# A change to a kernel

A Trainium2 kernel in Tile for eight cores. Each change is traced through the code before it is run; then its result is given, and at the end why.

## The inputs

From the reference program:

~~~python
D_MODEL = 1024
BATCH = 1
SEQ = 256
DEPTH = 2
GRID_W = 64
CTX_LEN = 256
D_A = 1024
CONV_W = 3
B_HEADS = 16
B_HEAD = 64
D_B = B_HEADS * B_HEAD
R_W = 64
R_A = 64
R_G = 128
GN_EPS = 64e-5
C_HEADS = 16
C_KV = 4
C_GROUP = C_HEADS // C_KV
HEAD_DIM = 64
WINDOW = 128
ATT_BLOCK = 128
ATT_SCALE = HEAD_DIM ** -0.5
ROPE_THETA = 10000.0
NEG_INF = -1e30
D_FF = 2816
NORM_EPS = 1e-6
N_BRANCH = 3
IN_SPLITS = (D_A, D_A, D_A, 3 * D_B, 2 * R_W, 2 * R_A, R_G,
             C_HEADS * HEAD_DIM, C_KV * HEAD_DIM, C_KV * HEAD_DIM, N_BRANCH * D_MODEL)
N_IN = sum(IN_SPLITS)
kernel_name = "hybrid_conv_rwkv7_swa_diffusion_trunk"
_drawn_inputs = setup_float32
def setup_float32(seed: int = 0) -> dict:
    key = jax.random.key(0)
    ks = iter(jax.random.split(key, 40))
    f = jnp.float32
    L = DEPTH
    def nrm(shape, scale):
        return jax.random.normal(next(ks), shape, f) * scale
    def gain(shape):
        return 1.0 + nrm(shape, 0.05)
    return {
        'x': nrm((BATCH, SEQ, D_MODEL), 1.0),
        'c': nrm((BATCH, D_MODEL), 1.0),
        'ctx': nrm((BATCH, CTX_LEN, D_MODEL), 1.0),
        'c_ctx': nrm((D_MODEL,), 1.0),
        'ada_w': nrm((L, D_MODEL, 6 * D_MODEL), 0.5 * D_MODEL ** -0.5),
        'ada_b': nrm((L, 6 * D_MODEL), 0.02),
        'norm1_g': gain((L, D_MODEL)),
        'w_in': nrm((L, D_MODEL, N_IN), D_MODEL ** -0.5),
        'conv_a_w': nrm((L, CONV_W, D_A), CONV_W ** -0.5),
        'a_out_w': nrm((L, D_A, D_MODEL), D_A ** -0.5),
        'rwkv_mu': jax.random.uniform(next(ks), (L, 2, 3 * D_B), f, 0.0, 0.4),
        'rwkv_w0': jax.random.uniform(next(ks), (L, 2, D_B), f, -6.0, -1.0),
        'rwkv_w2': nrm((L, 2, R_W, D_B), 0.5 * R_W ** -0.5),
        'rwkv_a0': nrm((L, 2, D_B), 0.1),
        'rwkv_a2': nrm((L, 2, R_A, D_B), R_A ** -0.5),
        'rwkv_g2': nrm((L, R_G, D_B), R_G ** -0.5),
        'rwkv_k_k': 0.85 + nrm((L, D_B), 0.05),
        'rwkv_k_a': gain((L, D_B)),
        'rwkv_r_k': nrm((L, B_HEADS, B_HEAD), 0.1),
        'rwkv_ln_g': gain((L, D_B)),
        'rwkv_ln_b': nrm((L, D_B), 0.02),
        'rwkv_out_w': nrm((L, D_B, D_MODEL), D_B ** -0.5),
        'attn_sink': nrm((L, C_HEADS), 0.5),
        'attn_out_w': nrm((L, C_HEADS * HEAD_DIM, D_MODEL), (C_HEADS * HEAD_DIM) ** -0.5),
        'w_o': nrm((L, D_MODEL, D_MODEL), D_MODEL ** -0.5),
        'norm2_g': gain((L, D_MODEL)),
        'ffn_up': nrm((L, D_MODEL, 2 * D_FF), D_MODEL ** -0.5),
        'ffn_conv': nrm((L, CONV_W, 2 * D_FF), CONV_W ** -0.5),
        'ffn_down': nrm((L, D_FF, D_MODEL), D_FF ** -0.5),
        'final_norm_g': gain((D_MODEL,)),
    }
def setup_float32(seed=0):
    import zlib
    import numpy as np
    out = dict(_drawn_inputs(seed))
    spreads = {}
    factors = {'rwkv_w2': 8.0,
     'rwkv_a0': 8.0,
     'rwkv_k_k': 4.118,
     'rwkv_k_a': 4.099,
     'rwkv_ln_g': 8.0,
     'rwkv_ln_b': 8.0,
     'attn_sink': 64.0,
     'norm2_g': 2.758}
    for name, (base, spread) in spreads.items():
        noise = np.random.default_rng([zlib.crc32(name.encode()), seed]).standard_normal(out[name].shape)
        drawn = base * np.exp(spread * noise) if base else spread * noise
        out[name] = __import__('jax').numpy.asarray(drawn.astype(out[name].dtype))
    for name, factor in factors.items():
        out[name] = (out[name] * factor).astype(out[name].dtype)
    return out
def setup_inputs():
    return {k: jnp.asarray(v).astype(jnp.bfloat16) for k, v in setup_float32(0).items()}
~~~

## The kernel

This version passes the check below. Parts that the changes do not touch are left out, as marked.

~~~python
import numpy as np
import ml_dtypes
import concourse.bass as bass
from concourse import mybir
A = mybir.AluOpType
F = mybir.ActivationFunctionType
BF = mybir.dt.bfloat16
F32 = mybir.dt.float32
C8 = ("core_a", "core_b", "hbm")
RG = [list(range(8))]
A2A = "R p S f -> S p R f"
KAP = float(np.exp(-0.5) * 0.5)
NT = 256
NPR = 58
LEVELS = (2, 4, 8, 16, 32, 64)
def input_shard_spec():
    last3 = (None, None, C8)
    return {
        "conv_a_w": last3, "a_out_w": last3, "rwkv_out_w": last3, "attn_out_w": last3,
        "rwkv_w0": last3, "rwkv_a0": last3,
        "rwkv_w2": (None, None, None, C8), "rwkv_a2": (None, None, None, C8), "rwkv_g2": last3,
        "rwkv_k_k": (None, C8), "rwkv_k_a": (None, C8), "rwkv_r_k": (None, C8, None),
        "rwkv_ln_g": (None, C8), "rwkv_ln_b": (None, C8),
        "attn_sink": (None, C8), "ffn_down": (None, C8, None),
    }
def _consts():
# ... lines 27 to 32 left out
    def add(name, a):
        nonlocal n
        a = np.asarray(a, dtype=np.float32).reshape(128, -1)
        cols[name] = (n, a.shape[1])
        parts.append(a)
        n += a.shape[1]
    add("ident", np.eye(128))
    add("ones", np.ones((128, 128)))
    blk = (s // 64 == t // 64).astype(np.float32)
    add("bones", blk)
    add("center", np.eye(128) - blk / 64.0)
    add("bmean", blk / 64.0)
    add("bone2", np.stack([i < 64, i >= 64], 1))
    parts.append(None)
    add("identS", np.concatenate([np.eye(64), np.eye(64)], 0))
    for d in range(2):
        strict = (s < t) if d == 0 else (s > t)
        incl = (s <= t) if d == 0 else (s >= t)
        add(f"m4_{d}", np.concatenate([strict, incl], 1))
    for d in range(2):
        r, c = s, t
        m = ((r % 2 == 1) & (c == r - 1)) if d == 0 else ((r % 2 == 0) & (c == r + 1))
        add(f"m1_{d}", (m.astype(np.float32) + np.eye(128)).T)
    for d in range(2):
        for b in LEVELS:
            m = np.zeros((128, 64), np.float32)
            for p in range(64 // b):
                lo = p * 2 * b
                rows = slice(lo + b, lo + 2 * b) if d == 0 else slice(lo, lo + b)
                m[rows, p * b:(p + 1) * b] = 1.0
                c0 = lo if d == 0 else lo + b
                for j in range(b):
                    m[c0 + j, p * b + j] = 1.0
            add(f"mw_{d}_{b}", m)
    dup = np.zeros((128, 128), np.float32)
    for m_ in range(128):
        dup[m_ % 64, m_] = 1.0
    add("dup", dup)
    perm = np.zeros((128, 128), np.float32)
    for m_ in range(128):
        if (m_ // 16) % 2 == 0:
            perm[m_ + 16, m_] = -1.0
        else:
            perm[m_ - 16, m_] = 1.0
    add("perm", perm)
    dperm = np.zeros((128, 128), np.float32)
    for m_ in range(128):
        dperm[:, m_] = perm[:, m_ % 64]
    dperm[64:] = 0.0
    add("dperm", dperm)
    q, k = s, t
    add("am0", np.where(k <= q, 0.0, -1e30))
    add("am1", np.where(k >= q, 0.0, -1e30))
    cut = parts.index(None) if False else [i for i, a in enumerate(parts) if a is None][0]
    early = np.concatenate(parts[:cut], 1).astype(ml_dtypes.bfloat16)
    packed = np.concatenate(parts[cut + 1:], 1).astype(ml_dtypes.bfloat16)
    tok = np.arange(256)
    ch = np.arange(128) % 64
    inv = 10000.0 ** (-(ch % 16).astype(np.float64) / 16.0)
    pos = np.where((ch // 32)[:, None] == 0, (tok // 64)[None, :], (tok % 64)[None, :])
    ang = pos * inv[:, None]
    rope = np.concatenate([np.cos(ang), np.sin(ang)], 1).astype(np.float32)
    return (early, packed), cols, rope
def kernel(tc, ins, outs):
    nc = tc.nc
    V, S, G, T = nc.vector, nc.scalar, nc.gpsimd, nc.tensor
    packed, ccols, rope_np = _consts()
    out = outs[0]
    from contextlib import ExitStack
    with ExitStack() as es:
        P = es.enter_context(tc.sbuf_pool(name="persist", bufs=1))
        W = es.enter_context(tc.sbuf_pool(name="work", bufs=2))
        PS = es.enter_context(tc.psum_pool(name="psum", bufs=1))
        body = _Body(tc, nc, ins, out, P, W, PS, packed, ccols, rope_np)
        body.run()
def _seq(*gens):
    for g in gens:
        if g is not None:
            yield from g
def _weave(*gens):
    live = []
    for g in gens:
        live.append(list(g) if isinstance(g, tuple) else [g, 1, 0])
    while live:
        for e in list(live):
            if e[2] > 0:
                e[2] -= 1
                continue
            for _ in range(e[1]):
                try:
                    next(e[0])
                except StopIteration:
                    live.remove(e)
                    break
        yield
def _idle(n):
    for _ in range(n):
        yield
def _drain(g):
    for _ in g:
        pass
class _Body:
    def __init__(self, tc, nc, ins, out, P, W, PS, packed, ccols, rope_np):
        self.tc, self.nc, self.ins, self.out = tc, nc, ins, out
        self.P, self.W, self.PS = P, W, PS
        self.packed, self.ccols, self.rope_np = packed, ccols, rope_np
        self.evn = 0
        self.uid = 0
    def pt(self, shape, dt=BF, name="p"):
        self.uid += 1
        return self.P.tile(list(shape), dt, name=f"{name}{self.uid}", tag=f"{name}{self.uid}")
    def wt(self, shape, tag, dt=BF, bufs=2):
        self.uid += 1
        return self.W.tile(list(shape), dt, name=f"{tag}_{self.uid}", tag=tag, bufs=bufs)
    def ps(self, shape, tag="mm", dt=F32):
        self.uid += 1
        bufs = {"mm": 3, "rk": 5}[tag]
        return self.PS.tile(list(shape), dt, name=f"ps_{tag}_{self.uid}", tag=tag, bufs=bufs)
    def c(self, name):
        o, n = self.ccols[name]
        return self.cst[:, o:o + n]
    def evac(self, o, i, scale=None):
        nc = self.nc
        self.evn ^= 1
        if self.evn:
            if scale is None:
                nc.scalar.activation(o, i, F.Copy)
            else:
                nc.scalar.activation(o, i, F.Copy, scale=scale)
        else:
            if scale is None:
                nc.vector.tensor_copy(o, i)
            else:
                nc.vector.tensor_scalar(out=o, in0=i, scalar1=scale, scalar2=None, op0=A.mult)
    def mmk(self, o, pairs):
        n = len(pairs)
        for i, (l, r) in enumerate(pairs):
            self.nc.tensor.matmul(o, l, r, start=(i == 0), stop=(i == n - 1))
    def setup(self):
        nc, ins = self.nc, self.ins
        sy, sc, G = nc.sync, nc.scalar, nc.gpsimd
        V, S, T = nc.vector, nc.scalar, nc.tensor
        pid = sy.partition_id()
        self.pid = pid
        ce_d = nc.inline_tensor(self.packed[0], name="cearly")
        cst_d = nc.inline_tensor(self.packed[1], name="cpack")
        rope_d = nc.inline_tensor(self.rope_np, name="rope")
        ne = self.packed[0].shape[1]
        self.cst = self.pt([128, ne + self.packed[1].shape[1]], BF, "cst")
        self.rope = self.pt([128, 512], F32, "rope")
        rA = self.pt([16, 128], BF, "rowsA")
        rA2 = self.pt([28, 128], BF, "rowsA2")
        rows = self.pt([96, 128], BF, "rowsB")
        V.memset(rows[:], 0.0)
        def prow(eng, r0, src, t=None):
            t = rows if t is None else t
            eng.dma_start(out=t[r0:r0 + src.shape[0], 0:src.shape[-1]], in_=src)
        xt, xo = {}, {}
        for s in "cl":
            xt[s] = self.wt([128, 2, 1024], "gx", BF, 6)
        xo = self.wt([64, 1024], "xown", BF, 1)
        self.xt, self.xo = xt, xo
        self.ada = {0: {}, 1: {}}
        self.w = {0: {}, 1: {}}
        adat = self.wt([128, 2, 8, 128], "gx", BF, 6)
        self.xn = {s: self.wt([128, 2, 1024], "gx", BF, 6) for s in "cl"}
        sc.dma_start(out=self.cst[:, 0:ne], in_=ce_d[:])
        sc.dma_start(out=xt["c"][:], in_=ins["ctx"][0].rearrange("(t p) c -> p t c", p=128))
        prow(G, 0, ins["c"][0].rearrange("(r q) -> r q", q=128), rA)
        prow(G, 8, ins["c_ctx"][:].rearrange("(r q) -> r q", q=128), rA)
        prow(sc, 0, ins["norm1_g"].rearrange("l (r q) -> (l r) q", q=128), rA2)
        self.sink = self.pt([128, 2, 2], F32, "sink")
        G.dma_start(out=self.sink[:], in_=ins["attn_sink"][:, :].unsqueeze(0).broadcast_to([128, 2, 2]))
        prow(G, 18, ins["rwkv_w0"].rearrange("l d q -> (l d) q"))
        prow(G, 22, ins["rwkv_a0"].rearrange("l d q -> (l d) q"))
        prow(G, 26, ins["rwkv_k_k"][:, :])
        prow(G, 28, ins["rwkv_k_a"][:, :])
        prow(G, 30, ins["rwkv_r_k"].rearrange("l h k -> l (h k)"))
        prow(G, 32, ins["rwkv_ln_g"][:, :])
        prow(G, 34, ins["rwkv_ln_b"][:, :])
        prow(G, 0, ins["conv_a_w"].rearrange("l t q -> (l t) q"))
        prow(G, 36, ins["norm2_g"].rearrange("l (r q) -> (l r) q", q=128))
        prow(G, 88, ins["final_norm_g"][:].rearrange("(r q) -> r q", q=128))
        with self.tc.manual_schedule(engines={mybir.EngineType.SP}):
            prow(sy, 16, ins["ada_b"].rearrange("l (m q) -> (l m) q", q=1024)[:, bass.ds(pid * 128, 128)], rA2)
            wa = ins["ada_w"][0].rearrange("(k p) c -> p k c", p=128)
            for m in range(2):
                sy.dma_start(out=adat[:, m], in_=wa[:, :, bass.ds(pid * 128 + 1024 * m, 128)])
                self.ada[0][m] = adat[:, m]
            prow(sy, 6, ins["rwkv_mu"].rearrange("l j (e q) -> (l j e) q", q=1024)[:, bass.ds(pid * 128, 128)])
            for i, w in enumerate((128, 128, 96)):
                prow(sy, 52 + 12 * i, ins["ffn_conv"].rearrange("l t (h q) -> (l t h) q", q=2816)[:, bass.ds(pid * 352 + i * 128, w)])
            sy.dma_start(out=xt["l"][:], in_=ins["x"][0].rearrange("(t p) c -> p t c", p=128))
            self.load_w(0, 5)
        self.cst_d, self.rope_d, self.ne = cst_d, rope_d, ne
        self.rows = rows
        self.rA, self.rA2 = rA, rA2
        self.diag = {}
    def setup_late(self, gate):
        ins, sy, pid = self.ins, self.nc.sync, self.pid
        with self.tc.manual_schedule(engines={mybir.EngineType.SP}):
            self.load_w(0, 0, gate)
            self.load_w(0, 6)
            for i, nm in enumerate(("ctx", "x")):
                sy.dma_start(out=self.xo[32 * i:32 * i + 32, :], in_=ins[nm][0][bass.ds(pid * 32, 32), :])
            sy.dma_start(out=self.cst[:, self.ne:], in_=self.cst_d[:])
            sy.dma_start(out=self.rope[:], in_=self.rope_d[:])
            self.load_w(0, 1)
            self.load_ada(0, (2, 3, 4, 5))
            self.load_w(0, 2)
            self.load_w(0, 3)
    def silu_c(self):
        nc = self.nc
        V, S, T, G = nc.vector, nc.scalar, nc.tensor, nc.gpsimd
        rA = self.rA
        ident = self.c("ident")
        cps = self.ps([128, 16], "rk", BF)
        T.transpose(cps[:], rA[:], ident[0:16, 0:16])
        cpa = self.ps([128, 28], "rk", BF)
        T.transpose(cpa[:], self.rA2[:], ident[0:28, 0:28])
        cth = self.pt([128, 16], F32, "cth")
        S.activation(cth[:], cps[:, 0:16], F.Tanh, scale=0.5)
        ch2 = self.pt([128, 16], F32, "ch2")
        V.tensor_scalar(out=ch2[:], in0=cps[:, 0:16], scalar1=0.5, scalar2=None, op0=A.mult)
        self.sc = self.pt([128, 2, 8], BF, "scb")
        V.scalar_tensor_tensor(out=self.sc[:].rearrange("p v k -> p (v k)"), in0=cth[:], scalar=1.0, in1=ch2[:], op0=A.add, op1=A.mult)
        self.PA = self.pt([128, 28], F32, "PA")
        V.tensor_copy(self.PA[:], cpa[:])
        self.PT = self.pt([128, 96], F32, "PT")
        self.dvA = self.pt([128, 8], F32, "dvA")
        self.dvK = self.pt([128, 2, 2], F32, "dvK")
        self.dvG = self.pt([128, 6], F32, "dvG")
        self.dvM = self.pt([128, 2, 3], F32, "dvM")
        self.ones_f = self.pt([128, 128], F32, "onesf")
        G.memset(self.ones_f[:], 1.0)
    def params(self):
        nc = self.nc
        V, T = nc.vector, nc.tensor
        pps = self.ps([128, 96], "rk", BF)
        T.transpose(pps[:], self.rows[:], self.c("ident")[0:96, 0:96])
        pt = self.PT
        V.tensor_copy(pt[:], pps[:])
        self.ident2 = self.pt([128, 128], BF, "ident2")
        V.tensor_scalar(out=self.dvA[:], in0=pt[:, 18:26], scalar1=0.5, scalar2=None, op0=A.mult)
        V.tensor_scalar(out=self.dvK[:, 0, :], in0=pt[:, 28:30], scalar1=0.5, scalar2=None, op0=A.mult)
        V.tensor_scalar(out=self.dvK[:, 1, :], in0=pt[:, 28:30], scalar1=-0.5, scalar2=1.0, op0=A.mult, op1=A.add)
        V.tensor_scalar(out=self.dvG[:], in0=pt[:, 30:36], scalar1=0.5, scalar2=None, op0=A.mult)
        m = pt[:, 6:18].rearrange("p (l j e) -> p l j e", l=2, j=2)
        V.tensor_tensor(out=self.dvM[:], in0=m[:, :, 0, :], in1=m[:, :, 1, :], op=A.add)
        V.tensor_scalar(out=self.dvM[:], in0=self.dvM[:], scalar1=-1.0, scalar2=1.0, op0=A.mult, op1=A.add)
    def col(self, name, l, j=0):
        pt = self.PT
        i = {"w0": lambda: self.dvA[:, 2 * l + j:2 * l + j + 1], "a0": lambda: self.dvA[:, 4 + 2 * l + j:5 + 2 * l + j],
             "ka": lambda: self.dvK[:, 0, l:l + 1], "ka1": lambda: self.dvK[:, 1, l:l + 1],
             "rk": lambda: self.dvG[:, l:l + 1], "lng": lambda: self.dvG[:, 2 + l:3 + l], "lnb": lambda: self.dvG[:, 4 + l:5 + l],
             "kk": lambda: pt[:, 26 + l:27 + l],
             "n0": lambda: self.PA[:, 8 * l:8 + 8 * l], "n1": lambda: pt[:, 36 + 8 * l:44 + 8 * l],
             "adab": lambda: self.PA[:, 16 + 6 * l:22 + 6 * l], "fng": lambda: pt[:, 88:96],
             "conv": lambda: pt[:, 3 * l + j:3 * l + j + 1]}[name]
        return i()
    def after(self, region, src):
        if src is not None:
            self.nc.gpsimd.tensor_copy(region, src)
    def after3(self, big, gate):
        if gate is not None:
            self.nc.gpsimd.tensor_copy(big[0:1, :, 0, 0:1], gate.unsqueeze(1).to_broadcast([1, 3, 1]))
    def tail_warm(self, l, n):
        if l == 1:
            self.warm(n)
    def warm(self, n):
        p = self.ps([128, 512], "mm")
        for _ in range(n):
            self.nc.tensor.matmul(p[:], self.c("ident"), self.cst[:, 0:512], start=True, stop=True)
    def load_ada(self, l, ms, gate=None):
        wa = self.ins["ada_w"][l].rearrange("(k p) c -> p k c", p=128)
        for m in ms:
            if m % 2 == 0:
                self._ada_t = self.wt([128, 2, 8, 128], "gx", BF, 6)
            t = self._ada_t[:, m % 2]
            self.after(t[0:1, 0, 0:1], gate)
            self.nc.sync.dma_start(out=t, in_=wa[:, :, bass.ds(self.pid * 128 + 1024 * m, 128)])
            self.ada[l][m] = t
    def load_w(self, l, part, gate=None):
        nc, ins = self.nc, self.ins
        sy = nc.sync
        pid = self.pid
        kvh = pid // 2
        w = self.w[l]
        wi = ins["w_in"][l].rearrange("(k p) c -> p k c", p=128)
        def ld(nm, src, n, tag=None):
            w[nm] = self.wt([128, 8, n], tag or f"w{nm}", BF, 1)
            self.after(w[nm][0:1, 0, 0:1], gate)
            sy.dma_start(out=w[nm][:], in_=src)
        if part == 5 or part == 0 and l == 1:
            ld("lora", wi[:, :, 6144:6528], 384)
        if part == 0:
            for nm, key in (("w2", "rwkv_w2"), ("a2", "rwkv_a2")):
                w[nm] = self.wt([128, 128], f"w{nm}", BF, 1)
                self.after(w[nm][0:1, 0:1], gate)
                sy.dma_start(out=w[nm][:], in_=ins[key][l].rearrange("d r c -> (d r) c"))
            self.wbig = self.wt([128, 3, 8, 128], "wrkv", BF, 1)
        rkv = {0: ((1, "k"),), 6: ((0, "r"), (2, "v"))}.get(part, ())
        if part == 0 and l == 1:
            rkv = ((1, "k"), (0, "r"), (2, "v"))
        if rkv and l == 1:
            self.after3(self.wbig, gate)
        for j, nm in rkv:
            w[nm] = self.wbig[:, j]
            if l == 0:
                self.after(w[nm][0:1, 0, 0:1], gate)
            sy.dma_start(out=w[nm], in_=wi[:, :, bass.ds(pid * 128 + (3072 + 1024 * j), 128)])
        if part == 1:
            w["g2"] = self.wt([128, 128], "wg2", BF, 1)
            sy.dma_start(out=w["g2"][:], in_=ins["rwkv_g2"][l])
            kv = w["kv"] = self.wt([128, 8, 128], "wkv", BF, 1)
            if gate is not None:
                self.nc.gpsimd.tensor_copy(kv[0:1, 0, 0:128:64], gate.to_broadcast([1, 2]))
            sy.dma_start(out=kv[:, :, 0:64], in_=wi[:, :, bass.ds(kvh * 64 + 7552, 64)])
            sy.dma_start(out=kv[:, :, 64:128], in_=wi[:, :, bass.ds(kvh * 64 + 7808, 64)])
            ld("q", wi[:, :, bass.ds(pid * 128 + 6528, 128)], 128)
            w["sink"] = self.sink[:, l, :]
        if part == 4 or part == 1 and l == 0:
            big2 = self.wt([128, 3, 8, 128], "wA", BF, 1)
            self.after3(big2, gate)
            for j, nm in enumerate(("cb", "cc", "cx")):
                w[nm] = big2[:, j]
                sy.dma_start(out=w[nm], in_=wi[:, :, bass.ds(pid * 128 + 1024 * j, 128)])
            big3 = self.wt([128, 3, 8, 128], "wB", BF, 1)
            self.after3(big3, gate)
            for j, nm in enumerate(("ga", "gb", "gc")):
                w[nm] = big3[:, j]
                sy.dma_start(out=w[nm], in_=wi[:, :, bass.ds(pid * 128 + (8064 + 1024 * j), 128)])
        if part == 2:
            for nm, key in (("oa", "a_out_w"), ("oc", "attn_out_w"), ("ob", "rwkv_out_w")):
                ld(nm, ins[key][l].rearrange("(k p) c -> p k c", p=128), 128)
            w["wo"] = self.wt([128, 8, 1024], "wwo", BF, 1)
            self.after(w["wo"][0:1, 0, 0:1], gate)
            sy.dma_start(out=w["wo"][:], in_=ins["w_o"][l].rearrange("(k p) c -> p k c", p=128))
        if part == 3:
            fu = ins["ffn_up"][l].rearrange("(k p) c -> p k c", p=128)
            ld("fv", fu[:, :, bass.ds(pid * 352 + 2816, 352)], 352)
            ld("fg", fu[:, :, bass.ds(pid * 352, 352)], 352)
            w["fd"] = self.wt([128, 3, 1024], "wA", BF, 1)
            fd = ins["ffn_down"][l]
            sy.dma_start(out=w["fd"][:, 0:2, :], in_=fd[0:256].rearrange("(k p) c -> p k c", p=128))
            sy.dma_start(out=w["fd"][0:96, 2, :], in_=fd[256:352])
    def build_diags(self, l, names, eng, js=None, gate=None):
        ident = self.c("ident")
        pt = self.PT
        def mk(nm, cols_ap, n):
            t = self.diag.get((l, nm)) if js is not None else None
            if t is None:
                t = self.wt([128, n, 128], f"dg{nm}", BF, 1)
            if gate is not None:
                eng.tensor_copy(t[0:1, :, 0:1], gate.unsqueeze(1).to_broadcast([1, n, 1]))
            for j in js or range(n):
                eng.tensor_scalar(out=t[:, j, :], in0=ident, scalar1=cols_ap(j), scalar2=None, op0=A.mult)
            self.diag[(l, nm)] = t
        def mucol(j):
            sec, tap = j // 3, j % 3
            if tap == 1:
                return self.dvM[:, l, sec:sec + 1]
            i = 6 + l * 6 + (3 if tap == 2 else 0) + sec
            return pt[:, i:i + 1]
        for nm in names:
            if nm == "mu":
                mk("mu", mucol, 9)
            else:
                mk("conv", lambda j: self.col("conv", l, j), 3)
    def ffncol(self, l, half, i, tap):
        o = 52 + 12 * i + l * 6 + tap * 2 + half
        return self.PT[:, o:o + 1]
    def ada_stage(self, l, ms, split=False):
        nc = self.nc
        T, V = nc.tensor, nc.vector
        n = len(ms)
        m0 = ms[0]
        ap = self.ps([128, 2 * n], "rk")
        for i, m in enumerate(ms):
            for k in range(8):
                T.matmul(ap[:, 2 * i:2 * i + 2], self.ada[l][m][:, k, :], self.sc[:, :, k], start=(k == 0), stop=(k == 7))
        mine = self.pt([128, n, 2], F32, f"mmine{l}{m0}_")
        V.tensor_tensor(out=mine[:], in0=ap[:].rearrange("p (m v) -> p m v", v=2),
                        in1=self.col("adab", l)[:, m0:m0 + n].unsqueeze(2).to_broadcast([128, n, 2]), op=A.add)
        mods = self.pt([128, 8, n, 2], F32, f"mods{l}{m0}_")
        self.exchange(mods[:], mine[:], repeat="R p m v -> S p R m v", stream=None)
        self._ada = (l, ms, mods)
        if split:
            self.setup_late(mine[0:1, 0, 0:1])
        else:
            self.ada_recv()
    def ada_recv(self):
        V = self.nc.vector
        l, ms, mods = self._ada
        if not hasattr(self, "mod"):
            self.mod = {(a, b): {} for a in range(2) for b in "cl"}
        for v, s in ((0, "l"), (1, "c")):
            d = self.mod[(l, s)]
            for i, m in enumerate(ms):
                j = m // 3
                if l == 1 and s == "c" and j == 1:
                    continue
                if m % 3 == 0:
                    d[f"sh{j}"] = mods[:, :, i, v]
                elif m % 3 == 1:
                    gs = self.pt([128, 8], F32, f"gs{l}{s}{j}_")
                    V.scalar_tensor_tensor(out=gs[:], in0=mods[:, :, i, v], scalar=1.0, in1=self.col(f"n{j}", l), op0=A.add, op1=A.mult)
                    d[f"gs{j}"] = gs
                else:
                    if j == 0:
                        gh = self.pt([128, 8], F32, f"gh{l}{s}_")
                        V.tensor_scalar(out=gh[:], in0=mods[:, :, i, v], scalar1=0.5, scalar2=None, op0=A.mult)
                        d["g0"] = gh[:]
                    else:
                        d["g1"] = mods[:, :, i, v]
    def rsq(self, x, n, mul, eps, dt=BF, pn=128):
        V = self.nc.vector
        v = self.wt([pn, n], f"rqv{n}", F32, 3)
        V.tensor_scalar(out=v[:], in0=x, scalar1=mul, scalar2=eps, op0=A.mult, op1=A.add)
        I32 = mybir.dt.int32
        z = self.wt([pn, n], f"rqy{n}", F32, 6)
        V.tensor_scalar(out=z[:].bitcast(I32), in0=v[:].bitcast(I32), scalar1=-0.5, scalar2=float(0x5f11343f), op0=A.mult, op1=A.add)
        u = self.wt([pn, n], f"rqu{n}", F32, 4)
        V.tensor_tensor(out=u[:], in0=z[:], in1=z[:], op=A.mult)
        w = self.wt([pn, n], f"rqu{n}", F32, 4)
        V.tensor_tensor(out=w[:], in0=u[:], in1=v[:], op=A.mult)
        q = self.wt([pn, n], f"rqu{n}", F32, 4)
        V.scalar_tensor_tensor(out=q[:], in0=w[:], scalar=-2.25338966, in1=w[:], op0=A.add, op1=A.mult)
        y = self.wt([pn, n], f"rqo{n}{dt}", dt, 3)
        V.scalar_tensor_tensor(out=y[:], in0=q[:], scalar=2.28257592, in1=z[:], op0=A.add, op1=A.mult)
        return y
    def head_rsq(self, sq, eps, tag="mm", warm=False):
        T = self.nc.tensor
        p = self.ps([128, 4], "rk")
        for t in range(2):
            T.matmul(p[:, 2 * t:2 * t + 2], sq[:, t * 128:(t + 1) * 128], self.c("bone2"), start=True, stop=True)
        if warm:
            self.warm(3)
        y = self.rsq(p[:], 4, eps[0], eps[1])
        o = self.ps([128, NT], tag)
        for t in range(2):
            for hh in range(2):
                T.matmul(o[hh * 64:hh * 64 + 64, t * 128:(t + 1) * 128], y[:, 2 * t + hh:2 * t + hh + 1].to_broadcast([128, 64]), self.c("ident"), start=True, stop=True)
        return o
    def norm_sq(self, s):
        S, V = self.nc.scalar, self.nc.vector
        if s == "c":
            self.ss = {}
        ss = self.ss[s] = self.wt([128, 2], "ss", F32, 2)
        for t in range(2):
            x, o = self.xt[s][:, t, :], self.xn[s][:, t, :]
            if s == "c" and t == 1:
                V.tensor_tensor_reduce(out=o, in0=x, in1=x, scale=1.0, scalar=0.0, op0=A.mult, op1=A.add, accum_out=ss[:, t:t + 1])
            else:
                S.activation(o, x, F.Square, accum_out=ss[:, t:t + 1])
    def norm_first(self, s):
        nc = self.nc
        V, S, T = nc.vector, nc.scalar, nc.tensor
        ident = self.c("ident")
        xt = self.xt[s]
        xn = self.xn[s]
        rr = self.rsq(self.ss[s][:], 2, 1.0 / 1024, 1e-6, F32)
        for t in range(2):
            V.tensor_scalar(out=xn[:, t, :], in0=xt[:, t, :], scalar1=rr[:, t:t + 1], scalar2=None, op0=A.mult)
        tp = []
        for k in range(0, 8, 4):
            p = self.ps([128, 4, 256], "mm" if s == "c" else "rk", BF)
            for kk in range(4):
                for t in range(2):
                    T.transpose(p[:, kk, t * 128:(t + 1) * 128], xn[:, t, (k + kk) * 128:(k + kk + 1) * 128], ident)
            tp.append(p)
        return tp
    def res_first(self):
        nc = self.nc
        po = self.ps([128, 8, 64], "rk", BF)
        for k in range(8):
            nc.tensor.transpose(po[:, k, :], self.xo[:, k * 128:(k + 1) * 128], self.c("ident")[0:64, 0:64])
        self.xres = {}
        for i, s in enumerate("cl"):
            xf = self.wt([128, 8, 32], f"xr{s}", F32, 2)
            nc.vector.tensor_copy(xf[:], po[:, :, 32 * i:32 * i + 32])
            self.xres[s] = xf
    def mod_first(self, s, tp, hs):
        nc = self.nc
        m = self.mod[(0, s)]
        h = self.wt([128, 8, NT], "h", BF, 2)
        self.hl = getattr(self, "hl", {})
        for k in range(8):
            i = tp[k // 4][:, k % 4, :]
            if k % 2 == 0 or k == 3:
                nc.vector.tensor_scalar(out=h[:, k, :], in0=i, scalar1=m["gs0"][:, k:k + 1], scalar2=m["sh0"][:, k:k + 1], op0=A.mult, op1=A.add)
            else:
                nc.scalar.activation(h[:, k, :], i, F.Identity, scale=m["gs0"][:, k:k + 1], bias=m["sh0"][:, k:k + 1])
            if k % 2 == 1:
                yield
        hs[s] = [h[:, k, :] for k in range(8)]
    def sumsq_rstd(self, x2, dt, warm=False):
        nc = self.nc
        sq = self.wt([128, 8, 32], "s", BF, 11)
        nc.scalar.activation(sq[:], x2[:], F.Square)
        pc = self.ps([32, 1], "mm")
        if warm:
            self.warm(3)
        self.mmk(pc[:], [(sq[:, k, :], self.c("ones")[:, 0:1]) for k in range(8)])
        if warm:
            self.warm(3)
        return self.rsq(pc[:], 1, 1.0 / 1024, 1e-6, dt, 32)
    def norm_mod(self, l, s, j, hs):
        nc = self.nc
        V, S, T, G = nc.vector, nc.scalar, nc.tensor, nc.gpsimd
        m = self.mod[(l, s)]
        x2 = self.xres[s]
        y = self.sumsq_rstd(x2, BF, j == 1 and (l == 1 or True))
        bc = lambda c: c.unsqueeze(2).to_broadcast([128, 8, 32])
        xg = self.wt([128, 8, 32], "sf", F32, 4)
        G.tensor_tensor(out=xg[:], in0=x2[:], in1=bc(m[f"gs{j}"][:]), op=A.mult)
        yield
        p = self.ps([128, 32], "mm")
        T.matmul(p[:], y[:, 0:1].to_broadcast([32, 128]), self.c("ident")[0:32, 0:32], start=True, stop=True)
        hx = self.wt([128, 8, 32], "sf", F32, 4)
        V.tensor_tensor(out=hx[:], in0=xg[:], in1=p[:].unsqueeze(1).to_broadcast([128, 8, 32]), op=A.mult)
        ho = self.wt([128, 8, 32], "s", BF, 11)
        V.tensor_tensor(out=ho[:], in0=hx[:], in1=bc(m[f"sh{j}"]), op=A.add)
        h = self.wt([128, 8, NT], "h", BF, 2)
        self.exchange(h[:], ho[:].rearrange("p k t -> p (k t)"), repeat="R p f -> S p R f", stream=s)
        hv = h[:].rearrange("p r (k t) -> p r k t", k=8)
        hs[s] = [hv[:, :, k, :] for k in range(8)]
        if j == 1:
            self.tail_warm(l, 7)
        yield from _idle(8)
    def proj(self, w, h, c0=0, cn=128):
        p = self.ps([cn, NT], "mm")
        self.mmk(p[:], [(w[:, k, c0:c0 + cn], h[k]) for k in range(8)])
        return p
    def tconv(self, dg, j0, x, w=128, tag="mm"):
        T = self.nc.tensor
        p = self.ps([w, NT], tag)
        T.matmul(p[:], dg[0:w, j0 + 1, 0:w], x[:], start=True, stop=False)
        T.matmul(p[:, 1:NT], dg[0:w, j0, 0:w], x[:, 0:NT - 1], start=False, stop=False)
        T.matmul(p[:, 0:NT - 1], dg[0:w, j0 + 2, 0:w], x[:, 1:NT], start=False, stop=True)
        return p
    def rwkv_prep(self, l, s, H, full, R):
        nc = self.nc
        V, S, T, G = nc.vector, nc.scalar, nc.tensor, nc.gpsimd
        w = self.w[l]
        h = H[s]
        tw = self.wt([128, NT], "s", BF, 11)
        S.activation(tw[:], self.proj(w["lora"], h, 0)[:], F.Tanh)
        yield
        al = self.wt([128, NT], "s", BF, 11)
        V.tensor_copy(al[:], self.proj(w["lora"], h, 128)[:])
        yield
        mu = self.diag[(l, "mu")]
        xk = self.wt([128, NT], "s", BF, 11)
        S.activation(xk[:], self.proj(w["k"], h)[:], F.Copy)
        yield
        th, tha = [], []
        for d in range(2):
            wp = self.ps([128, NT], "mm")
            T.matmul(wp[:], w["w2"][d * 64:d * 64 + 64, :], tw[d * 64:d * 64 + 64, :], start=True, stop=True)
            t = self.wt([128, NT], "sf", F32, 4)
            S.activation(t[:], wp[:], F.Tanh, scale=0.5, bias=self.col("w0", l, d))
            th.append(t)
            yield
        kp = self.tconv(mu, 3, xk)
        k = self.wt([128, NT], "k", BF, 1)
        S.activation(k[:], kp[:], F.Copy)
        sq = self.wt([128, NT], "s", BF, 11)
        S.activation(sq[:], kp[:], F.Square, scale=self.col("kk", l))
        yield
        for d in range(2):
            wp2 = self.ps([128, NT], "mm")
            T.matmul(wp2[:], w["a2"][d * 64:d * 64 + 64, :], al[d * 64:d * 64 + 64, :], start=True, stop=True)
            t2 = self.wt([128, NT], f"tha{d}", BF, 1)
            S.activation(t2[:], wp2[:], F.Tanh, scale=0.5, bias=self.col("a0", l, d))
            tha.append(t2)
            yield
        rs = self.head_rsq(sq, (1.0, 1e-12))
        if full:
            xr = self.wt([128, NT], "s", BF, 11)
            S.activation(xr[:], self.proj(w["r"], h)[:], F.Copy)
        yield
        kk = self.wt([128, NT], "kk", BF, 1)
        V.scalar_tensor_tensor(out=kk[:], in0=k[:], scalar=self.col("kk", l), in1=rs[:], op0=A.mult, op1=A.mult)
        yield
        E = []
        for d in range(2):
            C = self.wt([128, 2, 130], f"C{d}", F32, 1)
            z = 0 if d == 0 else 128
            G.memset(C[:, :, z:z + 1], 0.0)
            for c in range(2):
                src = th[d][:, c * 128:(c + 1) * 128]
                if d == 0:
                    V.tensor_tensor_scan(C[:, c, 1:129], self.ones_f[:], src, 0.0, A.add, A.add)
                else:
                    V.tensor_tensor_scan(C[:, c, 0:128][:, ::-1], self.ones_f[:], src[:, ::-1], 0.0, A.add, A.add)
            cm = self.wt([128, 2, 2], f"cm{d}", F32)
            G.tensor_scalar(out=cm[:, 0, :], in0=C[:, :, 64], scalar1=KAP, scalar2=None, op0=A.mult)
            G.tensor_scalar(out=cm[:, 1, :], in0=C[:, :, 64], scalar1=-KAP, scalar2=None, op0=A.mult)
            pm = self.wt([128, 2], f"pm{d}", F32)
            S.activation(pm[:], cm[:, 1, :], F.Exp)
            E1 = self.wt([128, 2, 130], f"E1{d}", BF, 1)
            E2 = self.wt([128, 2, 128], f"E2{d}", BF, 1)
            o = 1 if d == 0 else 0
            for c in range(2):
                S.activation(E1[:, c, 0:129], C[:, c, 0:129], F.Exp, scale=-KAP, bias=cm[:, 0, c:c + 1])
                S.activation(E2[:, c, :], C[:, c, o:o + 128], F.Exp, scale=KAP, bias=cm[:, 1, c:c + 1])
            pe = self.wt([128, 2], f"pe{d}", F32)
            G.tensor_copy(pe[:], E1[:, :, 128 if d == 0 else 0])
            E.append((E1, E2, pe, pm, o))
# ... lines 643 to 653 left out
        for d in range(2):
            E1, E2, pe, pm, o = E[d]
            AR = self.wt([128, 2, 2, 128], f"AR{d}")
            BK = self.wt([128, 2, 2, 128], f"BK{d}")
# ... lines 658 to 695 left out
    def rwkv_g(self, l, s, h, out):
        nc = self.nc
        w = self.w[l]
        gt = self.wt([128, NT], "s", BF, 11)
        nc.scalar.activation(gt[:], self.proj(w["lora"], h, 256)[:], F.Tanh, scale=0.5)
        nc.vector.tensor_scalar(out=gt[:], in0=gt[:], scalar1=1.0, scalar2=None, op0=A.add)
        gp = self.ps([128, NT], "mm")
        nc.tensor.matmul(gp[:], w["g2"][:], gt[:], start=True, stop=True)
        g = self.wt([128, NT], "g")
        nc.scalar.activation(g[:], gp[:], F.Copy)
        out[s] = g
        yield
    def rwkv_inv(self, sets, out):
        nc = self.nc
        V, S, T, G = nc.vector, nc.scalar, nc.tensor, nc.gpsimd
        ident = self.c("ident")
        Q = {}
        for s, d, R in sets:
            AR, BK = R[d]["AR"], R[d]["BK"]
            X = self.wt([128, 4, 4, 128], f"X{d}", BF, 2)
# ... lines 716 to 731 left out
            TT = self.wt([128, 4, 128], f"TT{d}", BF, 2)
# ... lines 733 to 741 left out
        def pre(s, d, R):
            AR, BK, vt = R[d]["AR"], R[d]["BK"], R["vt"]
            X = Q[(s, d)]["X"]
# ... lines 745 to 759 left out
        def sel(t, b, odd):
            return t.rearrange("p q (n e b) -> p q n e b", e=2, b=b)[:, :, :, 1 if odd else 0, :]
        for b in LEVELS:
            last = b == LEVELS[-1]
            n = 64 // b
            for s, d, R in sets:
                D = Q[(s, d)]
# ... lines 767 to 778 left out
            for s, d, R in sets:
                D = Q[(s, d)]
# ... lines 781 to 795 left out
        for s, d, R in sets:
            D0 = Q[(s, d)]
            X, TT, rhs, BKt = D0["X"], D0["TT"], D0["rhs"], D0["BKt"]
            AR = R[d]["AR"]
# ... lines 800 to 803 left out
            U = self.wt([128, 4, 128], f"U{d}", BF, 2)
# ... lines 805 to 817 left out
            GT = self.wt([128, 2, 64], f"GT{d}", BF, 2)
# ... lines 819 to 825 left out
    def rwkv_indep(self, l, s, R, DD, full):
        nc = self.nc
        V, S, T = nc.vector, nc.scalar, nc.tensor
        vt = R["vt"]
        for d in range(2):
            D = DD[(s, d)]
# ... lines 832 to 840 left out
        if full:
            py = self.ps([128, 2, 128], "rk")
            for c in range(2):
                for hh in range(2):
# ... lines 845 to 847 left out
                    for d in range(2):
                        D = DD[(s, d)]
# ... lines 850 to 856 left out
    def chain_step(self, R, D, d, c, Ss, nxt_pm):
        nc = self.nc
        V, T, G = nc.vector, nc.tensor, nc.gpsimd
        sc = self.wt([128, 1], f"scl{d}", F32, 3)
        G.tensor_tensor(out=sc[:], in0=R[d]["pe"][:, c:c + 1], in1=nxt_pm, op=A.mult)
        n = self.wt([128, 64], f"St{d}", BF, 4)
        if Ss is None:
            G.tensor_scalar(out=n[:], in0=D["Bv"][:, c, :], scalar1=sc[:, 0:1], scalar2=None, op0=A.mult)
            return n
        bs = self.wt([128, 64], f"Bs{d}", F32, 2)
        G.tensor_scalar(out=bs[:], in0=D["Bv"][:, c, :], scalar1=sc[:, 0:1], scalar2=None, op0=A.mult)
# ... lines 868 to 871 left out
        V.scalar_tensor_tensor(out=n[:], in0=p[:], scalar=sc[:, 0:1], in1=bs[:], op0=A.mult, op1=A.add)
        return n
    def rwkv_out(self, l, s, R, Ds, Sst, gg, eb):
        nc = self.nc
        V, S, T = nc.vector, nc.scalar, nc.tensor
# ... lines 877 to 880 left out
        py = self.ps([128, 2, 128], "rk")
# ... lines 882 to 904 left out
    def att_kv(self, l, s, h):
        nc = self.nc
        V, S, T = nc.vector, nc.scalar, nc.tensor
# ... lines 908 to 935 left out
    def rope_apply(self, p, dst, scale):
        nc = self.nc
        V, S, T = nc.vector, nc.scalar, nc.tensor
        x = self.wt([128, NT], "s", BF, 11)
        S.activation(x[:], p[:], F.Copy, scale=scale)
        pr = self.ps([128, NT], "mm")
        T.matmul(pr[:], self.c("perm"), x[:], start=True, stop=True)
        t = self.wt([128, NT], "s", BF, 11)
        V.tensor_tensor(out=t[:], in0=x[:], in1=self.rope[:, 0:NT], op=A.mult)
        t2 = self.wt([128, NT], "s", BF, 11)
        V.tensor_tensor(out=t2[:], in0=pr[:], in1=self.rope[:, NT:2 * NT], op=A.mult)
        V.tensor_tensor(out=dst, in0=t[:], in1=t2[:], op=A.add)
    def attn(self, l, s, h, ec):
        nc = self.nc
        V, S, T = nc.vector, nc.scalar, nc.tensor
# ... lines 951 to 963 left out
        def unit(t, hh):
            hs = slice(hh * 64, hh * 64 + 64)
            p = self.ps([128, 512], "mm")
            pn = p[:, 0:nk * 128]
            if s == "c":
                T.matmul(pn, q[hs, t * 128:(t + 1) * 128], kT[hs, 0:256], start=True, stop=True)
            else:
                T.matmul(pn, q[hs, t * 128:(t + 1) * 128], kT[hs, :], start=True, stop=False)
                mk = 3 if t == 0 else 2
                T.matmul(p[:, mk * 128:(mk + 1) * 128], ident, self.c(f"am{t}"), start=False, stop=True)
            st = self.wt([128, 6], "st", F32, 8)
            sk = w["sink"][:, hh:hh + 1]
            V.reduce_max(st[:, 0:1], pn, axis=mybir.AxisListType.X)
            V.tensor_scalar(out=st[:, 1:2], in0=st[:, 0:1], scalar1=sk, scalar2=-1.0, op0=A.max, op1=A.mult)
            yield
            e = self.wt([128, 4, 128], "pe_", BF, 2)
            ef = e[:, 0:nk, :].rearrange("p a b -> p (a b)")
            S.activation(ef, pn, F.Exp, bias=st[:, 1:2], accum_out=st[:, 2:3])
            S.activation(st[:, 3:4], sk, F.Exp, bias=st[:, 1:2])
            V.tensor_tensor(out=st[:, 4:5], in0=st[:, 2:3], in1=st[:, 3:4], op=A.add)
# ... lines 984 to 1004 left out
    def conv_branch(self, l, s, h, ea):
        nc = self.nc
        V, S, T = nc.vector, nc.scalar, nc.tensor
# ... lines 1008 to 1022 left out
    def gates(self, l, s, h, out):
        r = out[s] = []
        for nm in ("ga", "gb", "gc"):
            t = self.wt([128, NT], f"{nm}t{s}", BF, 1)
            self.nc.scalar.activation(t[:], self.proj(self.w[l][nm], h)[:], F.Tanh, scale=0.5)
            r.append(t)
            yield
    def exchange(self, dst, src, stream=None, **pattern):
        tc = self.tc
        with tc.collective(replica_groups=RG, shared_outs=[dst], sems=1, stream=stream) as cc:
            (recv,) = cc.sems
            inc = cc.remote_dma_broadcast_einops(dst, src, remote_sem=recv, **pattern)
            cc.wait_inc(recv, inc, acquire=[dst])
    def gather(self, mine, tag, s, bufs=2):
        e = self.wt([128, 8, NT], "gx", BF, 6)
        self.exchange(e[:], mine, repeat="R p f -> S p R f", stream=s)
        return e
    def merge(self, l, s, gts, eas, ebs, ecs):
        nc = self.nc
        V, S, T = nc.vector, nc.scalar, nc.tensor
# ... lines 1043 to 1065 left out
    def resid(self, s, p, g):
        V = self.nc.vector
        t = self.wt([128, 8, 32], "sf", F32, 4)
        V.tensor_tensor(out=t[:], in0=p[:], in1=g.unsqueeze(2).to_broadcast([128, 8, 32]), op=A.mult)
        x2 = self.wt([128, 8, 32], f"xr{s}", F32, 2)
        V.tensor_tensor(out=x2[:], in0=t[:], in1=self.xres[s][:], op=A.add)
        self.xres[s] = x2
    def ffn(self, l, s, hs):
        nc = self.nc
        V, S, T = nc.vector, nc.scalar, nc.tensor
# ... lines 1076 to 1129 left out
    def final(self):
        nc = self.nc
        V, S, T = nc.vector, nc.scalar, nc.tensor
# ... lines 1133 to 1161 left out
    def layer_env(self):
        return dict(R={"c": {}, "l": {}}, DD={}, g={}, ea={}, eb={}, ec={}, gt={}, xg={}, h2={}, xn={}, Sst={})
    def stream(self, l, s, h, E, full):
        R, DD, Sst = E["R"], E["DD"], E["Sst"]
# ... lines 1166 to 1186 left out
        def state():
            yield from self.rwkv_indep(l, s, R[s], DD, full)
            while not ("prep_l" in E and "prep_c" in E):
                yield
            yield from self.chain(s, R, DD, Sst, s == "l")
            if not full:
                return
            Ds = [DD[(s, d)] for d in range(2)]
            Ss = [{c: Sst[(s, d, c)] for c in range(2)} for d in range(2)]
            yield from self.rwkv_out(l, s, R[s], Ds, Ss, E["g"], E["eb"])
        if not full:
            yield from state()
            return
        if defer:
            yield from _weave((late, 2, 0), state())
# ... lines 1202 to 1248 left out
        def extra():
            for _ in range(60):
                yield
            self.ada_stage(0, (2, 3, 4, 5))
# ... lines 1253 to 1255 left out
~~~

## The check

Each version is built for the chip and then run in the instruction-level simulator with its race detector on. The run must end, and the outputs must be finite and agree with the reference within bounds. A version can fail by a data race, a semaphore race, a deadlock, NaN or inf, wrong values, a read of memory that it has not written, or a refusal by the build. The simulator fills memory that was never written with NaN and refuses most reads of bytes that still belong to an earlier tile. Tile gives a tile its slot at its first write; tiles of one tag take their slots in the order in which the code first writes them, while other ready work may be reordered; a deadlock over slots is found when the kernel is built.

## Change 1, to the kernel above

~~~diff
--- before.py
+++ after.py
@@ -445,10 +445,14 @@
                         d["g0"] = gh[:]
                     else:
                         d["g1"] = mods[:, :, i, v]
-    def rsq(self, x, n, mul, eps, dt=BF, pn=128):
+    def rsq(self, x, n, mul, eps, dt=BF, pn=128, pool=True):
         V = self.nc.vector
         v = self.wt([pn, n], f"rqv{n}", F32, 3)
         V.tensor_scalar(out=v[:], in0=x, scalar1=mul, scalar2=eps, op0=A.mult, op1=A.add)
+        if pool:
+            y = self.wt([pn, n], f"rqo{n}{dt}", dt, 3)
+            self.nc.gpsimd.tensor_scalar(out=y[:], in0=v[:], scalar1=-0.5, scalar2=None, op0=A.pow)
+            return y
         I32 = mybir.dt.int32
         z = self.wt([pn, n], f"rqy{n}", F32, 6)
         V.tensor_scalar(out=z[:].bitcast(I32), in0=v[:].bitcast(I32), scalar1=-0.5, scalar2=float(0x5f11343f), op0=A.mult, op1=A.add)
~~~

### Trace

1. The diff has two hunks in effect, both inside `rsq`.
 - The signature gains `pool=True` as a last keyword, so every caller that does not name it takes the new path.
 - After `v` is written, a branch allocates `y` from tag `rqo{n}{dt}` (3 slots), writes it with `gpsimd.tensor_scalar(... op0=A.pow)` and returns. Tags `rqy{n}` and `rqu{n}` are no longer written. No PSUM tile, semaphore or DRAM tensor is named.

2. Could a positional argument now land in `pool`? The printed calls are `self.rsq(p[:], 4, eps[0], eps[1])`, `self.rsq(self.ss[s][:], 2, 1.0 / 1024, 1e-6, F32)` and `self.rsq(pc[:], 1, 1.0 / 1024, 1e-6, dt, 32)`. The longest fills x, n, mul, eps, dt, pn and stops before `pool`. Calls inside the left-out parts cannot be checked, but the old signature had no seventh positional parameter for them to fill.

3. Does GpSimd touch PSUM? In `head_rsq`, x is `p` [128,4] in PSUM, and in `sumsq_rstd` it is `pc` [32,1] in PSUM. Both are read by `V.tensor_scalar(out=v[:], in0=x, ...)`, which stays on Vector. The Pool instruction reads `v`, an F32 tile of W (`sbuf_pool`), and writes `y`, also in W. The Trainium skill's PSUM page bars GpSimd from PSUM; neither operand is there.

4. Is the instruction form legal? `tensor_scalar` on gpsimd with one immediate and `scalar2=None` appears in the passing code for `cm[:, 0, :]`, with F32 input and output. Here the output may be bf16; `chain_step` writes the BF tile `n` with the same form on G. Only `A.pow` is new. The Trainium skill does not say which ALU operators GpSimd accepts, so a refusal remains possible and is carried to the verdict as residual risk. Nothing printed contradicts support.

5. Value check. Old path: z is a bit-trick estimate, w = z²v, result z(w² - 2.25338966w + 2.28257592).
 - For v = 1, bits 0x3f800000 = 1065353216; half is 532676608; 0x5f11343f is about 1595028543; the difference 1062351935 is 0x3f52343f, so z is about 0.821.
 - w = 0.674, w² = 0.454, the bracket is 0.454 - 1.519 + 2.283 = 1.218, and the result is 1.000.
 So the old routine computes v^-0.5, with positive sign. The new operator with in0=v, scalar -0.5 gives v^-0.5 provided the order is in0 to the power scalar, the order `in0 op scalar` that other uses take. No missing factor appears.

6. Can v be zero or negative, making pow inf or NaN? In `sumsq_rstd` and `norm_first`, v = sum of squares/1024 + 1e-6, at least 1e-6, so y is at most 1000. In `rwkv_prep`, eps is `(1.0, 1e-12)`: v is at least 1e-12, y at most 1e6, finite in fp32 and in bf16. The sums come from Square outputs times `bone2` entries of 0 or 1, hence non-negative. Left-out callers (`rwkv_out`, `final`) are not judged.

7. Written bytes: `v` is written whole over [pn, n] before the Pool read, and `y` is written whole over [pn, n]. Readers use `rr[:, t:t+1]` with n=2, `y[:, 2*t+hh:...]` up to column 3 with n=4, and `y[:, 0:1]` on 32 partitions. All are inside.

8. Slots: `rqv` has 3 slots and its only reader after the change is the Pool instruction; previously z and the u product read it. `rqo` still has 3 slots and one first write per call, in the same code order. Call 4 with n=4 waits for the readers of y from call 1, two groups of matmuls in `head_rsq`, which are emitted in the same call. No tile held later is needed to free them, so no new cycle forms. Dropping `rqy` and `rqu` frees space; nothing grows.

9. Ordering across engines, in the printed code: Vector writes v, Pool reads it, then TensorE or Vector reads y. Tile makes each wait from these tracked tiles. `norm_mod` then issues `G.tensor_tensor(out=xg[:], ...)`, which does not read y, so there is no Pool-to-Pool dependence. The partition split across Q7 cores is also harmless, since pow reads and writes the same partitions. Could Pool sit behind a gate copy, such as `after(...)` from `setup_late`, and block? That gate reads `mine`, made by Vector from the ada matmuls and `PA`; none of those reads an `rsq` result in layer 0. Delay only.

10. Riskiest new access: the Pool pow on `v`, closed for memory by `v = self.wt([pn, n], f"rqv{n}", F32, 3)` and for values by the added eps. What remains open is operator acceptance in the build and the unseen callers. The forecast is that the version passes, with a build refusal the next likeliest outcome.

Verdict before the run: it passes the check (chance of passing: 82 in 100).

### Result

The version was refused by the build.

~~~text
AssertionError: tensor_scalar on nc.gpsimd: op0=pow and op1=bypass must each be one of bypass, add, subtract, mult, max, min, is_equal, is_gt, is_ge, is_le, is_lt, the Pool engine's TENSOR_SCALAR op set (neuron-cc: NCC_IXCG966 "Instruction engine check failed (Pool)"; a bit-vector op pair is a Vector-engine-only form there, NCC_IBIR766). not_equal and the bit-vector ops run on nc.vector.tensor_scalar; divide, pow, mod and abs_max on neither engine's tensor_scalar
~~~

## Trying a fix

The message names `tensor_scalar` on `nc.gpsimd` with `op0=pow` and `op1=bypass`. That is the added line `self.nc.gpsimd.tensor_scalar(out=y[:], in0=v[:], scalar1=-0.5, scalar2=None, op0=A.pow)`; the absent second scalar gives the bypass, which is allowed. `pow` is not in the Pool set, and the message rules it out on both engines' `tensor_scalar`, so changing the engine alone cures nothing. `pool=True` sends every printed caller there. Step 4 left this acceptance open. One repair is to form the root from permitted operators and still do it on Pool. The old estimate and polynomial need only mult and add. The int32 estimate `z` stays on Vector, where the passing kernel has it, and the polynomial goes to Pool. No other printed line uses `A.pow`.

~~~diff
--- before.py
+++ after.py
@@ -450,11 +450,22 @@
         v = self.wt([pn, n], f"rqv{n}", F32, 3)
         V.tensor_scalar(out=v[:], in0=x, scalar1=mul, scalar2=eps, op0=A.mult, op1=A.add)
-        if pool:
-            y = self.wt([pn, n], f"rqo{n}{dt}", dt, 3)
-            self.nc.gpsimd.tensor_scalar(out=y[:], in0=v[:], scalar1=-0.5, scalar2=None, op0=A.pow)
-            return y
         I32 = mybir.dt.int32
         z = self.wt([pn, n], f"rqy{n}", F32, 6)
         V.tensor_scalar(out=z[:].bitcast(I32), in0=v[:].bitcast(I32), scalar1=-0.5, scalar2=float(0x5f11343f), op0=A.mult, op1=A.add)
+        if pool:
+            G = self.nc.gpsimd
+            u = self.wt([pn, n], f"rqu{n}", F32, 4)
+            G.tensor_tensor(out=u[:], in0=z[:], in1=z[:], op=A.mult)
+            w = self.wt([pn, n], f"rqu{n}", F32, 4)
+            G.tensor_tensor(out=w[:], in0=u[:], in1=v[:], op=A.mult)
+            a = self.wt([pn, n], f"rqu{n}", F32, 4)
+            G.tensor_scalar(out=a[:], in0=w[:], scalar1=-2.25338966, scalar2=None, op0=A.add)
+            q = self.wt([pn, n], f"rqu{n}", F32, 4)
+            G.tensor_tensor(out=q[:], in0=a[:], in1=w[:], op=A.mult)
+            b = self.wt([pn, n], f"rqu{n}", F32, 4)
+            G.tensor_scalar(out=b[:], in0=q[:], scalar1=2.28257592, scalar2=None, op0=A.add)
+            y = self.wt([pn, n], f"rqo{n}{dt}", dt, 3)
+            G.tensor_tensor(out=y[:], in0=b[:], in1=z[:], op=A.mult)
+            return y
         u = self.wt([pn, n], f"rqu{n}", F32, 4)
         V.tensor_tensor(out=u[:], in0=z[:], in1=z[:], op=A.mult)
~~~

Pool now receives only mult and add, with all its operands in SBUF, so the refusal should go. The arithmetic matches the passing routine. Five `rqu` tiles share four slots: the fifth reuses that of `u`, read last by the product `w`, so no cycle forms. Tags and space equal the passing kernel's. The remaining risks are the bf16 output of Pool `tensor_tensor` and a Pool order that meets a gate copy; both look small. Chance of passing: 87 in 100.

The patched version passed the check.

The run confirms that the build accepts the Pool form and that the outputs agree with the reference; the patched version was not run on a chip. The patch cures the fault for the check: the refused operator is gone and the polynomial runs on Pool. It gives up the single-instruction root, as six Pool instructions replace it, and the estimate `z` stays on Vector, where the change had dropped it.

## Why change 1 failed

The rule comes from the build's own message: an operator that a Pool `tensor_scalar` carries must belong to that instruction's listed set, whatever the shapes, dtypes or memory. With `pool=True` as the default, the first `rsq` call traced reaches the refused line. Before the change the root was formed on Vector by a bit-level estimate and a polynomial of `A.mult` and `A.add`, so no line asked for the operator at all.

On a chip. The build refuses this version, so no program exists and nothing reaches a chip.

The trace in hindsight. Step 4 went wrong. It noted that "Only `A.pow` is new", then closed with "Nothing printed contradicts support", treating silence as permission. The `tensor_scalar` lines printed on G and V use only mult, add and max. That did not prove a refusal, but it left the new operator without any support, and step 10 still ranked a pass first. Step 4's "the same form on G" is also inexact: the line of `chain_step` that writes `n` on G takes the scalar operand `sc[:, 0:1]`, not an immediate. Knowing the Pool operator set settles the case from the one added line.

Step 1's "two hunks in effect" miscounts: the diff has one hunk. Step 8's "z and the u product" is loosely worded: in the old code `v` is read by the `z` line and by the line of `w`, which multiplies `u` by `v`, and the line that writes `u` does not read `v`. Step 8's "Call 4 with n=4" also shows its wait only for calls made through `head_rsq`. Step 5 converts the constant wrongly: 0x5f11343f is 1594963007, not about 1595028543, so at v = 1 the difference is 1062286399, which is 0x3f51343f, and z is about 0.817, not 0.821. The old result is still about 1.000, so the conclusion of the step stands. The run of the patched version showed no second fault.

To carry over. When a change moves arithmetic to GpSimd or introduces a new ALU operator, check that operator against the set allowed for that exact instruction form on that engine. Where it is refused, the same value can often be built from operators in the set, as here from mult and add.
